# A change to a kernel

A Trainium2 kernel in Tile for eight cores. Each change is traced through the code before it is run; then its result is given, and at the end why.

## The inputs

From the reference program:

~~~python
D_MODEL = 1024
BATCH = 1
SEQ = 1024
DEPTH = 2
HEAD_DIM = 64
D_ATTN = D_MODEL // 2
ATTN_HEADS = D_ATTN // HEAD_DIM
Q_BLOCK = 128
D_CONV = D_MODEL // 4
CONV_K = 3
D_POOL = D_MODEL // 4
POOL_WINDOWS = (2, 4, 8, 16)
POOL_GROUPS = len(POOL_WINDOWS)
POOL_GROUP_DIM = D_POOL // POOL_GROUPS
POOL_OUT_DIM = D_MODEL // POOL_GROUPS
N_BRANCHES = 3
D_FF = -(-8 * D_MODEL // (3 * 256)) * 256
EPS = 1e-6
IN_SIZES = (D_ATTN, D_ATTN, D_ATTN, ATTN_HEADS, D_CONV, D_CONV, D_CONV, D_POOL, N_BRANCHES * D_MODEL)
D_IN = sum(IN_SIZES)
IN_SPLITS = tuple(int(v) for v in np.cumsum(IN_SIZES)[:-1])
kernel_name = "fox_conv_pool_gated_hybrid"
_drawn_inputs = setup_float32
def setup_float32(seed: int = 0) -> dict:
    key = jax.random.key(0)
    ks = jax.random.split(key, 16)
    nrm = lambda k, shape, fan_in: jax.random.normal(k, shape, jnp.float32) * (fan_in ** -0.5)
    return {
        "x": jax.random.normal(ks[0], (BATCH, SEQ, D_MODEL), jnp.float32),
        "norm_mix_g": 1.0 + 0.02 * jax.random.normal(ks[1], (DEPTH, D_MODEL), jnp.float32),
        "w_in": nrm(ks[2], (DEPTH, D_MODEL, D_IN), D_MODEL),
        "forget_b": jax.random.uniform(ks[3], (DEPTH, ATTN_HEADS), jnp.float32, 2.0, 5.0),
        "q_norm_g": 1.0 + 0.02 * jax.random.normal(ks[4], (DEPTH, HEAD_DIM), jnp.float32),
        "k_norm_g": 1.0 + 0.02 * jax.random.normal(ks[5], (DEPTH, HEAD_DIM), jnp.float32),
        "w_attn_out": nrm(ks[6], (DEPTH, D_ATTN, D_MODEL), D_ATTN),
        "conv_w": nrm(ks[7], (DEPTH, CONV_K, D_CONV), CONV_K),
        "w_conv_out": nrm(ks[8], (DEPTH, D_CONV, D_MODEL), D_CONV),
        "pool_w": nrm(ks[9], (DEPTH, POOL_GROUPS, POOL_GROUP_DIM, POOL_OUT_DIM), POOL_GROUP_DIM),
        "pool_scale": 1.0 + 0.1 * jax.random.normal(ks[10], (DEPTH, D_MODEL), jnp.float32),
        "w_o": nrm(ks[11], (DEPTH, D_MODEL, D_MODEL), D_MODEL),
        "norm_ffn_g": 1.0 + 0.02 * jax.random.normal(ks[12], (DEPTH, D_MODEL), jnp.float32),
        "w_ffn_in": nrm(ks[13], (DEPTH, D_MODEL, 2 * D_FF), D_MODEL),
        "w_ffn_out": nrm(ks[14], (DEPTH, D_FF, D_MODEL), D_FF),
    }
def setup_float32(seed=0):
    import zlib
    import numpy as np
    out = dict(_drawn_inputs(seed))
    spreads = {}
    factors = {'q_norm_g': 8.0, 'k_norm_g': 8.0, 'norm_ffn_g': 3.173}
    for name, (base, spread) in spreads.items():
        noise = np.random.default_rng([zlib.crc32(name.encode()), seed]).standard_normal(out[name].shape)
        drawn = base * np.exp(spread * noise) if base else spread * noise
        out[name] = __import__('jax').numpy.asarray(drawn.astype(out[name].dtype))
    for name, factor in factors.items():
        out[name] = (out[name] * factor).astype(out[name].dtype)
    return out
def setup_inputs():
    return {k: jnp.asarray(v).astype(jnp.bfloat16) for k, v in setup_float32(0).items()}
~~~

## The kernel

This version passes the check below. Parts that the changes do not touch are left out, as marked.

~~~python
import numpy as np
import ml_dtypes
from concourse import mybir
import concourse.bass as bass
BF = mybir.dt.bfloat16
F32 = mybir.dt.float32
FH = mybir.dt.float16
I32 = mybir.dt.int32
AF = mybir.ActivationFunctionType
ALU = mybir.AluOpType
AX = mybir.AxisListType
EPS = 1e-6
# ... lines 13 to 19 left out
def _consts():
    i = np.arange(128)
    ident = np.eye(128)
    triu = (i[:, None] <= i[None, :]).astype(np.float64)
# ... lines 24 to 28 left out
    ones = np.ones((128, 128))
    base = np.concatenate([ident, triu, sh1, sh2, co1, co2, mask, ones], axis=1)
    bands = np.zeros((8, 128, 384))
    for core in range(8):
# ... lines 33 to 38 left out
        first = np.where((d >= 0) & (d < w), 1.0 / cnt, 0.0) - ident
        bands[core] = np.concatenate([cur, prev, first], axis=1)
    return base.astype(ml_dtypes.bfloat16), bands.astype(ml_dtypes.bfloat16)
def kernel(tc, ins, outs):
# ... lines 43 to 50 left out
    W = es.enter_context(tc.sbuf_pool(name="w", bufs=1))
    P = es.enter_context(tc.sbuf_pool(name="p", bufs=1))
    PS = es.enter_context(tc.psum_pool(name="ps", bufs=1))
    pid = nc.sync.partition_id()
    dma = nc.sync.dma_start
    last_pe = [None]
    def matmul(*a, **k):
        last_pe[0] = nc.tensor.matmul(*a, **k)
        return last_pe[0]
    def transpose(*a):
        last_pe[0] = nc.tensor.transpose(*a)
        return last_pe[0]
    def bank(name, dt=F32):
        return PS.tile([128, 512 if dt == F32 else 1024], dt, name=name, tag="b", bufs=8)
    pend = deque()
# ... lines 66 to 82 stand in the diff
    cbv = base_d[:, :].rearrange("p (a b) -> p a b", a=8)
    nc.scalar.dma_start(out=CB[:, 0, :], in_=cbv[:, 0, :])
    ident, triu, sh1, sh2, co1, co2, maskn, ones = [CB[:, i, :] for i in range(8)]
    gvec = W.tile([128, 4, 8], BF, name="gvec")
    def load_g(i):
        src = ins["norm_mix_g" if i < 2 else "norm_ffn_g"][i % 2].rearrange("(k p) -> p k", p=128)
        return nc.scalar.dma_start(out=gvec[:, i, :], in_=src)
    load_g(0)
    nc.scalar.dma_start(out=CB[:, 1:8, :], in_=cbv[:, 1:8, :])
    wt = {}
    bands = W.tile([128, 3, 128], BF, name="bands")
    def load_weights(l, which):
# ... lines 95 to 154 stand in the diff
            src = ins["w_ffn_out"][l].rearrange("(r q) d -> r q d", q=352)
# ... lines 156 to 167 stand in the diff
    for c in range(2):
        nc.gpsimd.memset(actp[c][96:128, 2], 0.0)
    Zt = [W.tile([128, 5, 32], BF, name=f"Z{c}") for c in range(2)]
    nc.gpsimd.memset(Zt[0][:, 0, :], 0.0)
    def exchange(dst, src, stream, **pat):
        with tc.collective(replica_groups=GROUPS, shared_outs=[dst], sems=1, stream=stream) as cc:
            (recv,) = cc.sems
            inc = cc.remote_dma_broadcast_einops(dst, src, remote_sem=recv, **pat)
            cc.wait_inc(recv, inc, acquire=[dst])
            return cc.last_trigger
    def allgather(dst, src, stream):
        return exchange(dst, src, stream, repeat="R p f -> S p R f")
    def alltoall(dst, src, stream):
        return exchange(dst, src, stream, rearrange="R p S f -> S p R f")
    hT, NS = {}, {}
    MAGIC = float(0x5F3759DF + 0x40000000 - 0x400000)
# ... lines 184 to 188 left out
        for _ in range(2):
# ... lines 190 to 192 left out
    def gather_h(c, h):
        H = P.tile([128, 8, 512], FH, name="H", tag=f"H{c}")
        trig = allgather(H[:], h[:].rearrange("p k t -> p (k t)"), f"s{c}")
        hT[c] = H[:].rearrange("p r (k t) -> p r k t", k=8)
        return trig
    def update_norm(c, gi, pos, scale):
        x = xT[c]
        sq = P.tile([128, 8, 64], BF, name="sq", tag=f"sq{c}")
        xg = P.tile([128, 8, 64], F32, name="xg", tag=f"xg{c}")
        for hf in range(2):
            hs = slice(4 * hf, 4 * hf + 4)
# ... lines 204 to 210 stand in the diff
        sq, xg = NS[c]
        ps = bank("nps")
        for k in range(8):
            matmul(ps[:, 0:64], ones, sq[:, k, :], start=(k == 0), stop=(k == 7))
        w = P.tile([128, 64], F32, name="nv", tag=f"nv{c}")
        y = P.tile([128, 64], F32, name="ny", tag=f"ny{c}")
        t = P.tile([128, 64], F32, name="nt", tag=f"nt{c}")
        nc.vector.tensor_scalar(out=w[:], in0=ps[:, 0:64], scalar1=-0.5 / 1024, scalar2=-0.5 * EPS,
                                op0=ALU.mult, op1=ALU.add)
        rsqrt_neghalf(w[:], y[:], t[:])
# ... lines 221 to 287 stand in the diff
        cw = wt["cw", l]
# ... lines 289 to 304 stand in the diff
            ps = bank("pg")
# ... lines 306 to 312 stand in the diff
            alltoall(RXg[c][:].rearrange("p r j t -> p r (j t)"), gp[:].rearrange("p r j t -> p r (j t)"), f"s{c}")
    def G_small(c, l):
        T = Tt[c]
        ZJ = Ut[c, "z"]
        smf = wt["smf", l]
# ... lines 318 to 325 stand in the diff
        pt = bank("pqk", FH)
        qn = QN[c]
        for t in range(4):
            transpose(pt[:, t * 128:(t + 1) * 128], qn[:, 2 * t:2 * t + 2, :].rearrange("p a d -> p (a d)"), idh[:])
        nc.scalar.activation(qaug[0:64, sl], pt[0:64, 0:512], AF.Copy)
        nc.vector.tensor_scalar(out=kaug[0:64, sl], in0=pt[64:128, 0:512], scalar1=smf[64:128, 0:1], scalar2=None,
                                op0=ALU.mult)
# ... lines 333 to 413 stand in the diff
    def M_pre(c):
        RP = RXp[c]
# ... lines 416 to 427 stand in the diff
            M_pre(c)
        Ak, Uk, Dk, mgs = MS[c]
        RG = RXg[c]
        if True:
            ycp, ya = bank("ycp"), bank("ya")
            for mm_ in range(4):
                m = hf * 4 + mm_
                o = slice(256 + mm_ * 64, 320 + mm_ * 64)
                matmul(ycp[:, o], wt["p", l][:, m // 2, (m % 2) * 128:(m % 2) * 128 + 128], Dk[:, m // 2, :],
                       start=True, stop=True)
            for mm_ in range(4):
                m = hf * 4 + mm_
                o = slice(mm_ * 64, mm_ * 64 + 64)
                for k in range(2):
                    matmul(ycp[:, o], wt["c", l][:, k, m * 128:(m + 1) * 128], Uk[:, k, :], start=(k == 0), stop=(k == 1))
            for mm_ in range(4):
                m = hf * 4 + mm_
                o = slice(mm_ * 64, mm_ * 64 + 64)
                for k in range(4):
                    matmul(ya[:, o], wt["a", l][:, k, m * 128:(m + 1) * 128], Ak[:, k, :], start=(k == 0), stop=(k == 3))
            hs = slice(4 * hf, 4 * hf + 4)
            ms = [P.tile([128, 4, 64], BF, name=f"m{b}", tag=f"m{b}", bufs=2) for b in range(3)]
            mg = P.tile([128, 4, 64], BF, name="mg", tag=f"mg{c}{hf}")
            srcs = (ya[:, 0:256], ycp[:, 0:256], ycp[:, 256:512])
            for b in (2, 1, 0):
                nc.vector.scalar_tensor_tensor(out=ms[b][:], in0=RG[:, hs, b, :], scalar=1.0,
                                               in1=srcs[b].rearrange("p (m t) -> p m t", m=4), op0=ALU.add, op1=ALU.mult)
                if b == 1:
# ... lines 456 to 462 stand in the diff
        for hf in range(2):
            for m in range(8):
                for k in range(4):
                    matmul(pos[m // 4][:, (m % 4) * 64:(m % 4) * 64 + 64],
                           wt["o", l][:, hf * 4 + k, m * 128:(m + 1) * 128], mgs[hf][:, k, :],
# ... lines 468 to 474 stand in the diff
        H = hT[c]
        n = 128 if j < 2 else 96
        js = slice(j * 128, j * 128 + n)
        if h == 0:
            FB[c] = [bank("pgt")]
        else:
            FB[c].append(bank("pup"))
        ps = FB[c][h]
        if True:
# ... lines 484 to 490 stand in the diff
            th = P.tile([128, 512], BF, name="th", tag="th", bufs=2)
            nc.scalar.activation(th[0:n], pg[0:n], AF.Tanh, scale=0.5)
            s = P.tile([128, 512], F32, name="s", tag="s", bufs=2)
            nc.vector.scalar_tensor_tensor(out=s[0:n], in0=th[0:n], scalar=1.0, in1=pg[0:n], op0=ALU.add, op1=ALU.mult)
            nc.vector.scalar_tensor_tensor(out=actp[c][0:n, j, :, :], in0=s[0:n].rearrange("p (s t) -> p s t", s=8),
                                           scalar=0.5, in1=pu[0:n].rearrange("p (s t) -> p s t", s=8),
                                           op0=ALU.mult, op1=ALU.mult)
# ... lines 498 to 504 stand in the diff
        n = 128 if j < 2 else 96
        for m in range(8):
            for r in range(8):
                matmul(pfs[m // 4][:, (m % 4) * 64:(m % 4) * 64 + 64], wt["fo", l][0:n, r, j, m * 128:(m + 1) * 128],
# ... lines 509 to 515 stand in the diff
            update_norm(c, 1, pfs, 1.0)
    def final(c, h, pf):
        xb = P.tile([128, 4, 64], BF, name="xb", tag=f"xb{c}{h}")
        nc.vector.tensor_tensor(out=xb[:], in0=pf[:, 0:256].rearrange("p (m t) -> p m t", m=4),
                                in1=xT[c][:, 4 * h:4 * h + 4], op=ALU.add)
        pt = bank("po", BF)
        for k in range(4):
            q = k // 2
            transpose(pt[q * 64:q * 64 + 64, (k % 2) * 128:(k % 2) * 128 + 128], xb[:, k, :], ident)
        fo = P.tile([128, 256], BF, name="fo", tag=f"fo{c}{h}")
        nc.vector.tensor_copy(fo[:], pt[:, 0:256])
        if h == 0:
            FINS[c] = P.tile([128, 2, 8, 256], BF, name="FIN", tag=f"H{c}")
        FIN = FINS[c][:, h]
        allgather(FIN, fo[:], f"s{c}")
        for q in range(2):
            eng = nc.sync if q == 0 else nc.scalar
            f0 = h * 512 + q * 256
            eng.dma_start(out=out[0, c * 512:(c + 1) * 512, f0:f0 + 256].rearrange("(r t) f -> t r f", t=64),
                          in_=FINS[c][q * 64:q * 64 + 64, h])
# ... lines 536 to 554 stand in the diff
    for k in range(8):
        transpose(pt0[:, k * 128:(k + 1) * 128], X0[:, k * 128:(k + 1) * 128], ident)
# ... lines 557 to 654 stand in the diff
~~~

## The check

Each version is built for the chip and then run in the instruction-level simulator with its race detector on. The run must end, and the outputs must be finite and agree with the reference within bounds. A version can fail by a data race, a semaphore race, a deadlock, NaN or inf, wrong values, a read of memory that it has not written, or a refusal by the build. The simulator fills memory that was never written with NaN and refuses most reads of bytes that still belong to an earlier tile. Tile gives a tile its slot at its first write; tiles of one tag take their slots in the order in which the code first writes them, while other ready work may be reordered; a deadlock over slots is found when the kernel is built.

## Change 1, to the kernel above

~~~diff
--- before.py
+++ after.py
@@ -66,17 +66,24 @@
     def after(inst, on):
         tc.add_manual_dep(inst.ins, on.ins.name,
                           mybir.DependencyInfo(mybir.DependencyClass.Sync, mybir.DependencyReason.DATA), reason="pace")
-    def pace(n=1):
-        for _ in range(n):
-            if not pend:
-                return
-            i = pend.popleft()()
+    budget = [0.0]
+    PE_SHARE = 0.6
+    def pace(us):
+        if not pend:
+            budget[0] = 0.0
+            return
+        budget[0] += us * PE_SHARE
+        while pend and budget[0] >= pend[0][0]:
+            cost, fn = pend.popleft()
+            budget[0] -= cost
+            i = fn()
             if last_pe[0] is not None:
                 after(i, last_pe[0])
     def flush():
         while pend:
-            pend.popleft()()
-    X0 = P.tile([128, 1024], BF, name="X0", tag="E", bufs=2)
+            pend.popleft()[1]()
+    XS = P.tile([128, 4096], BF, name="XS", tag="EB")
+    X0 = XS[:, 0:1024]
     for c in range(2):
         dma(out=X0[c * 64:(c + 1) * 64, :], in_=ins["x"][0, bass.ds(pid * 64 + c * 512, 64), :])
     CB = W.tile([128, 8, 128], BF, name="CB")
@@ -95,60 +102,60 @@
         wi = ins["w_in"]
         def cols(off, n):
             return wi[l, :, bass.ds(pid * n + off, n)].rearrange("(k p) f -> p k f", p=128)
-        def q(**kw):
-            pend.append(lambda: dma(**kw))
+        def q(us, **kw):
+            pend.append((us, lambda: dma(**kw)))
         if which == "tok":
             t = W.tile([128, 8, 321], BF, name=f"wtok{l}", tag="wtok")
             sm = W.tile([128, 4], BF, name=f"sm{l}", tag="sm")
             cw = W.tile([128, 3, 32], BF, name=f"cw{l}", tag="cw")
             smf = W.tile([128, 2], F32, name=f"smf{l}", tag="smf")
             for j in range(3):
-                q(out=t[:, :, j * 64:(j + 1) * 64], in_=cols(512 * j, 64))
+                q(0.73, out=t[:, :, j * 64:(j + 1) * 64], in_=cols(512 * j, 64))
             for j in range(4):
-                q(out=t[:, :, 192 + 32 * j:224 + 32 * j], in_=cols(1544 + 256 * j, 32))
-            q(out=t[:, :, 320:321], in_=cols(1536, 1))
-            q(out=sm[64:128, 0:1], in_=ins["q_norm_g"][l].rearrange("(p o) -> p o", o=1))
-            q(out=sm[64:128, 1:2], in_=ins["k_norm_g"][l].rearrange("(p o) -> p o", o=1))
-            q(out=sm[:, 2:3], in_=ins["forget_b"][l:l + 1, :].broadcast_to([128, 1]))
+                q(0.45, out=t[:, :, 192 + 32 * j:224 + 32 * j], in_=cols(1544 + 256 * j, 32))
+            q(0.45, out=t[:, :, 320:321], in_=cols(1536, 1))
+            q(0.05, out=sm[64:128, 0:1], in_=ins["q_norm_g"][l].rearrange("(p o) -> p o", o=1))
+            q(0.05, out=sm[64:128, 1:2], in_=ins["k_norm_g"][l].rearrange("(p o) -> p o", o=1))
+            q(0.05, out=sm[:, 2:3], in_=ins["forget_b"][l:l + 1, :].broadcast_to([128, 1]))
             def fin():
                 i = dma(out=cw[:], in_=ins["conv_w"][l:l + 1].broadcast_to([128, 3, 32]))
                 nc.vector.scalar_tensor_tensor(out=smf[64:128, 0:1], in0=sm[64:128, 0:1], scalar=0.125,
                                                in1=sm[64:128, 1:2], op0=ALU.mult, op1=ALU.mult)
                 nc.vector.tensor_copy(smf[:, 1:2], sm[:, 2:3])
                 return i
-            pend.append(fin)
+            pend.append((0.2, fin))
             wt["tok", l], wt["cw", l], wt["smf", l] = t, cw, smf
         elif which == "gate":
             t = W.tile([128, 3, 8, 128], BF, name=f"wg{l}", tag="wg")
             for b in range(3):
-                q(out=t[:, b], in_=cols(2568 + 1024 * b, 128))
+                q(1.5, out=t[:, b], in_=cols(2568 + 1024 * b, 128))
             wt["gate", l] = t
         elif which == "mix":
             pw = W.tile([64, 4, 256], BF, name=f"pw{l}", tag="pw")
-            sc = P.tile([64, 1024], BF, name=f"psc{l}", tag="ET", bufs=2)
+            sc = W.tile([64, 1024], BF, name=f"psc{l}", tag="psc")
             cv = W.tile([128, 2, 1024], BF, name=f"wc{l}", tag="wc")
             a = W.tile([128, 4, 1024], BF, name=f"wa{l}", tag="wa")
             o = W.tile([128, 8, 1024], BF, name=f"wo{l}", tag="wo")
-            q(out=pw[:], in_=ins["pool_w"][l].rearrange("g p f -> p g f"))
+            q(0.4, out=pw[:], in_=ins["pool_w"][l].rearrange("g p f -> p g f"))
             def fin():
                 i = dma(out=sc[:], in_=ins["pool_scale"][l:l + 1, :].broadcast_to([64, 1024]))
                 nc.vector.tensor_tensor(out=pw[:], in0=pw[:], in1=sc[:].rearrange("p (g f) -> p g f", g=4), op=ALU.mult)
                 return i
-            pend.append(fin)
-            q(out=cv[:], in_=ins["w_conv_out"][l].rearrange("(k p) f -> p k f", p=128))
+            pend.append((0.2, fin))
+            q(1.5, out=cv[:], in_=ins["w_conv_out"][l].rearrange("(k p) f -> p k f", p=128))
             wa = ins["w_attn_out"][l].rearrange("(k p) f -> p k f", p=128)
             for k in range(0, 4, 2):
-                q(out=a[:, k:k + 2], in_=wa[:, k:k + 2])
+                q(1.5, out=a[:, k:k + 2], in_=wa[:, k:k + 2])
             wo = ins["w_o"][l].rearrange("(k p) f -> p k f", p=128)
             for k in range(0, 8, 2):
-                q(out=o[:, k:k + 2], in_=wo[:, k:k + 2])
+                q(1.5, out=o[:, k:k + 2], in_=wo[:, k:k + 2])
             wt["a", l], wt["c", l], wt["p", l], wt["o", l] = a, cv, pw, o
         elif which == "fi":
             t = W.tile([128, 8, 2, 352], BF, name=f"wfi{l}", tag="wfi")
             for h in range(2):
                 src = ins["w_ffn_in"][l, :, bass.ds(pid * 352 + 2816 * h, 352)].rearrange("(k p) f -> p k f", p=128)
                 for k in range(0, 8, 4):
-                    q(out=t[:, k:k + 4, h, :], in_=src[:, k:k + 4])
+                    q(1.1, out=t[:, k:k + 4, h, :], in_=src[:, k:k + 4])
             wt["fi", l] = t
         elif which == "fo":
             t = W.tile([128, 8, 3, 1024], BF, name=f"wfo{l}", tag="wfo")
@@ -156,12 +163,18 @@
             for r in range(0, 8, 2):
                 for j in range(3):
                     n = 128 if j < 2 else 96
-                    q(out=t[0:n, r:r + 2, j, :], in_=src[r:r + 2, j * 128:j * 128 + n, :].rearrange("r p d -> p r d"))
+                    q(1.5, out=t[0:n, r:r + 2, j, :], in_=src[r:r + 2, j * 128:j * 128 + n, :].rearrange("r p d -> p r d"))
             wt["fo", l] = t
     xT = [W.tile([128, 8, 64], F32, name=f"xT{c}") for c in range(2)]
-    kaug = W.tile([66, 1024], FH, name="kaug")
-    qaug = W.tile([66, 1024], FH, name="qaug")
+    kaug = W.tile([98, 1024], FH, name="kaug")
+    qaug = W.tile([98, 1024], FH, name="qaug")
+    Tt = [W.tile([128, 4, 256], BF, name=f"T{c}") for c in range(2)]
+    nc.gpsimd.memset(qaug[64:96, :], 0.0)
     nc.gpsimd.memset(qaug[64:66, :], 32.0)
+    nc.gpsimd.memset(kaug[64:96, :], 0.0)
+    nc.gpsimd.memset(kaug[96:98, :], -32.0)
+    for c in range(2):
+        nc.gpsimd.memset(Tt[c][:, :, 0:64], 1.0)
     idh = W.tile([128, 128], FH, name="idh")
     nc.vector.tensor_copy(idh[:], ident)
     actp = [W.tile([128, 3, 8, 64], BF, name=f"actp{c}") for c in range(2)]
@@ -204,7 +217,7 @@
             nc.vector.scalar_tensor_tensor(out=x[:, hs], in0=pos[hf][:, 0:256].rearrange("p (m t) -> p m t", m=4),
                                            scalar=scale, in1=x[:, hs], op0=ALU.mult, op1=ALU.add)
             nc.scalar.activation(sq[:, hs], x[:, hs], AF.Square)
-        nc.vector.tensor_tensor(out=xg[:], in0=x[:], in1=gvec[:, gi, :].unsqueeze(2).broadcast_to([128, 8, 64]),
+        nc.gpsimd.tensor_tensor(out=xg[:], in0=x[:], in1=gvec[:, gi, :].unsqueeze(2).broadcast_to([128, 8, 64]),
                                 op=ALU.mult)
         NS[c] = (sq, xg)
     def norm_rest(c):
@@ -221,67 +234,69 @@
         h = P.tile([128, 8, 64], FH, name="h", tag=f"h{c}")
         nc.vector.tensor_tensor(out=h[:], in0=xg[:], in1=y[:].unsqueeze(1).broadcast_to([128, 8, 64]), op=ALU.mult)
         return gather_h(c, h)
-    Tt, tot, RXg, RXp, Ut, QN = {}, {}, {}, {}, {}, {}
+    RXg, RXp, Ut, QN = {}, {}, {}, {}
     QKt = {}
     def P_tile(c, l, t):
         H = hT[c]
         wtok, smf = wt["tok", l], wt["smf", l]
         if t == 0:
-            Tt[c] = P.tile([128, 4, 192], BF, name=f"T{c}{l}", tag=f"T{c}")
-            QKt[c] = (P.tile([128, 4, 128], F32, name="QK", tag="QK"), P.tile([128, 4], F32, name="zf", tag=f"zf{c}"))
+            QKt[c] = (P.tile([128, 4, 128], F32, name="QK", tag=f"QK{c}"), P.tile([128, 4], F32, name="zf", tag=f"zf{c}"),
+                      P.tile([128, 8], F32, name="ssq", tag=f"ssq{c}"))
         T = Tt[c]
-        QK, zf = QKt[c]
-        if True:
-            ps = bank("ptok")
-            for k in range(8):
-                for hf in range(2):
-                    matmul(ps[hf * 64:hf * 64 + 64, 0:321], H[:, 2 * t + hf, k, :], wtok[:, k, :],
-                           start=(k == 0), stop=(k == 7))
-            nc.scalar.activation(T[:, t, :], ps[:, 128:320], AF.Copy)
-            nc.vector.tensor_copy(QK[:, t, :], ps[:, 0:128])
-            nc.vector.tensor_scalar(out=zf[:, t:t + 1], in0=ps[:, 320:321], scalar1=smf[:, 1:2], scalar2=None, op0=ALU.add)
-            pace()
-        if t == 3:
-            P_post(c)
-    def P_post(c):
-        QK, zf = QKt[c]
-        sq = P.tile([128, 8, 64], F32, name="qksq", tag="qksq")
+        QK, zf, ssq = QKt[c]
+        ps = bank("ptok")
+        for k in range(8):
+            for hf in range(2):
+                matmul(ps[hf * 64:hf * 64 + 64, 0:321], H[:, 2 * t + hf, k, :], wtok[:, k, :],
+                       start=(k == 0), stop=(k == 7))
+        jk = P.tile([128, 64], BF, name="jk", tag="jk", bufs=2)
+        for a in range(2):
+            nc.scalar.activation(jk[:], ps[:, a * 64:a * 64 + 64], AF.Square, accum_out=ssq[:, 2 * t + a:2 * t + a + 1])
+        nc.vector.tensor_scalar(out=zf[:, t:t + 1], in0=ps[:, 320:321], scalar1=smf[:, 1:2], scalar2=None, op0=ALU.add)
+        nc.vector.tensor_copy(QK[:, t, :], ps[:, 0:128])
+        nc.scalar.activation(T[:, t, 64:256], ps[:, 128:320], AF.Copy)
+        pace(1.43)
+    def P_post(c, l):
+        QK, zf, ssq = QKt[c]
         qk = QK[:].rearrange("p t (a d) -> p t a d", a=2)
-        nc.vector.tensor_tensor(out=sq[:].rearrange("p (t a) d -> p t a d", a=2), in0=qk, in1=qk, op=ALU.mult)
-        cmb = P.tile([128, 12], F32, name="cmb", tag=f"cmb{c}")
-        nc.vector.reduce_sum(cmb[:, 0:8], sq[:], axis=AX.X)
-        nc.vector.tensor_scalar(out=cmb[:, 0:8], in0=cmb[:, 0:8], scalar1=1.0 / 64, scalar2=EPS, op0=ALU.mult, op1=ALU.add)
-        az = P.tile([128, 8], F32, name="az", tag=f"az{c}")
-        nc.scalar.activation(az[:, 0:4], zf[:], AF.Abs)
-        nc.scalar.activation(az[:, 0:4], az[:, 0:4], AF.Exp, scale=-1.0)
-        nc.vector.tensor_scalar(out=cmb[:, 8:12], in0=az[:, 0:4], scalar1=1.0, scalar2=None, op0=ALU.add)
-        nc.vector.tensor_scalar(out=az[:, 4:8], in0=zf[:], scalar1=-1.0, scalar2=0.0, op0=ALU.mult, op1=ALU.max)
-        lg = P.tile([128, 12], F32, name="lg", tag=f"lg{c}")
-        nc.scalar.activation(lg[:], cmb[:], AF.Ln)
-        rq = P.tile([128, 8], F32, name="rq", tag=f"rq{c}")
-        nc.scalar.activation(rq[:], lg[:, 0:8], AF.Exp, scale=-0.5)
+        V = nc.vector
+        az = P.tile([128, 8, 4], F32, name="az", tag=f"az{c}")
+        rq = P.tile([128, 3, 8], F32, name="rq", tag=f"rq{c}")
+        hl = P.tile([128, 2, 4], BF, name="hl", tag=f"hl{c}")
+        y, t = rq[:, 1, :], rq[:, 2, :]
+        V.scalar_tensor_tensor(out=az[:, 0, :], in0=zf[:], scalar=-1.0, in1=zf[:], op0=ALU.mult, op1=ALU.max)
+        V.tensor_scalar(out=rq[:, 0, :], in0=ssq[:], scalar1=-0.5 / 64, scalar2=-0.5 * EPS, op0=ALU.mult, op1=ALU.add)
+        w = rq[:, 0, :]
+        e, u, y0, E, a, b, g = [az[:, i, :] for i in range(1, 8)]
+        nc.scalar.activation(e, az[:, 0, :], AF.Exp, scale=-1.0)
+        V.tensor_scalar(out=y.bitcast(I32), in0=w.bitcast(I32), scalar1=1, scalar2=None, op0=ALU.logical_shift_right)
+        V.tensor_scalar(out=g, in0=zf[:], scalar1=-1.0, scalar2=0.0, op0=ALU.mult, op1=ALU.max)
+        V.tensor_scalar(out=y.bitcast(I32), in0=y.bitcast(I32), scalar1=-1.0, scalar2=MAGIC, op0=ALU.mult, op1=ALU.add)
+        V.tensor_scalar(out=u, in0=e, scalar1=-0.307, scalar2=1.0, op0=ALU.mult, op1=ALU.add)
+        V.tensor_tensor(out=t, in0=y, in1=y, op=ALU.mult)
+        V.tensor_tensor(out=y0, in0=u, in1=e, op=ALU.mult)
+        V.tensor_tensor(out=t, in0=t, in1=w, op=ALU.mult)
+        nc.scalar.activation(E, y0, AF.Exp)
+        V.scalar_tensor_tensor(out=y, in0=t, scalar=1.5, in1=y, op0=ALU.add, op1=ALU.mult)
+        V.tensor_tensor(out=t, in0=y, in1=y, op=ALU.mult)
+        V.scalar_tensor_tensor(out=b, in0=e, scalar=1.0, in1=E, op0=ALU.add, op1=ALU.add)
+        V.scalar_tensor_tensor(out=a, in0=e, scalar=1.0, in1=E, op0=ALU.add, op1=ALU.subtract)
+        V.tensor_tensor(out=t, in0=t, in1=w, op=ALU.mult)
+        V.reciprocal(b, b)
+        V.scalar_tensor_tensor(out=y, in0=t, scalar=1.5, in1=y, op0=ALU.add, op1=ALU.mult)
+        V.tensor_tensor(out=a, in0=a, in1=b, op=ALU.mult)
+        V.tensor_tensor(out=y0, in0=y0, in1=g, op=ALU.add)
         qn = P.tile([128, 8, 64], FH, name="qn", tag=f"qn{c}")
-        nc.vector.tensor_tensor(out=qn[:].rearrange("p (t a) d -> p t a d", a=2), in0=qk,
-                                in1=rq[:].rearrange("p (t a) -> p t a", a=2).unsqueeze(3).broadcast_to([128, 4, 2, 64]),
-                                op=ALU.mult)
+        V.tensor_tensor(out=qn[:].rearrange("p (t a) d -> p t a d", a=2), in0=qk,
+                        in1=y.rearrange("p (t a) -> p t a", a=2).unsqueeze(3).broadcast_to([128, 4, 2, 64]),
+                        op=ALU.mult)
+        V.scalar_tensor_tensor(out=y0, in0=a, scalar=2.0, in1=y0, op0=ALU.mult, op1=ALU.add)
+        V.tensor_copy(hl[:, 0, :], y0)
+        V.tensor_tensor(out=hl[:, 1, :], in0=y0, in1=hl[:, 0, :], op=ALU.subtract)
         QN[c] = qn
-        pre = P.tile([128, 5], F32, name="pre", tag=f"pre{c}")
-        nl = P.tile([128, 4], F32, name="nl", tag=f"nl{c}")
-        nc.vector.tensor_tensor(out=nl[:], in0=lg[:, 8:12], in1=az[:, 4:8], op=ALU.add)
-        if c == 0:
-            nc.vector.memset(pre[:, 0:1], 0.0)
-        else:
-            nc.vector.tensor_copy(pre[:, 0:1], tot[0][:, 4:5])
-        for t in range(4):
-            nc.vector.tensor_tensor(out=pre[:, t + 1:t + 2], in0=pre[:, t:t + 1], in1=nl[:, t:t + 1], op=ALU.add)
-        tot[c] = pre
-        hl = P.tile([128, 4, 4], BF, name="hl", tag=f"hl{c}")
-        nc.vector.tensor_copy(hl[:, 0, :], nl[:])
-        nc.vector.tensor_tensor(out=hl[:, 1, :], in0=nl[:], in1=hl[:, 0, :], op=ALU.subtract)
-        nc.vector.tensor_copy(hl[:, 2, :], pre[:, 0:4])
-        nc.vector.tensor_tensor(out=hl[:, 3, :], in0=pre[:, 0:4], in1=hl[:, 2, :], op=ALU.subtract)
         cc = P.tile([128, 4, 2], FH, name="cc", tag=f"cc{c}")
         Ut[c, "c"] = (hl, cc)
+        G_conv(c, l)
     GP = {}
     def G_conv(c, l):
         T = Tt[c]
@@ -289,16 +304,15 @@
         Z = Zt[c]
         if c == 1:
             nc.gpsimd.tensor_copy(Z[:, 0, :], Zt[0][:, 4, :])
-        nc.vector.tensor_tensor(out=Z[:, 1:5, :], in0=T[:, :, 64:96], in1=T[:, :, 128:160], op=ALU.mult)
+        nc.gpsimd.tensor_tensor(out=Z[:, 1:5, :], in0=T[:, :, 128:160], in1=T[:, :, 192:224], op=ALU.mult)
         ZJ = P.tile([128, 3, 5, 32], BF, name="ZJ", tag=f"ZJ{c}")
         for j in range(3):
-            nc.vector.tensor_tensor(out=ZJ[:, j], in0=Z[:], in1=cw[:, j, :].unsqueeze(1).broadcast_to([128, 5, 32]),
+            nc.gpsimd.tensor_tensor(out=ZJ[:, j], in0=Z[:], in1=cw[:, j, :].unsqueeze(1).broadcast_to([128, 5, 32]),
                                     op=ALU.mult)
         Ut[c, "z"] = ZJ
     def gate(c, l, b):
         H = hT[c]
         if b == 0:
-            G_conv(c, l)
             GP[c] = P.tile([128, 8, 3, 64], BF, name="gp", tag=f"gp{c}")
         gp = GP[c]
         if True:
@@ -306,7 +320,7 @@
             for k in range(8):
                 matmul(ps[:], wt["gate", l][:, b, k, :], H[:, :, k, :], start=(k == 0), stop=(k == 7))
                 if k == 4:
-                    pace()
+                    pace(2.1)
             nc.scalar.activation(gp[:, :, b, :], ps[:].rearrange("p (s t) -> p s t", s=8), AF.Tanh, scale=0.5)
         if b == 2:
             RXg[c] = P.tile([128, 8, 3, 64], BF, name="RXg", tag=f"RX{c}")
@@ -318,8 +332,17 @@
         sl = slice(c * 512, (c + 1) * 512)
         hl, cc = Ut[c, "c"]
         pc = bank("pc")
-        for i, m in enumerate((triu, triu, ones, ones)):
-            matmul(pc[:, 0:4], m, hl[:, i, :], start=(i == 0), stop=(i == 3))
+        terms = [(pc[:, 0:4], triu, hl[:, i, :]) for i in range(2)]
+        for t in range(3):
+            for i in range(2):
+                terms.append((pc[:, t + 1:4], ones, hl[:, i, t:t + 1].broadcast_to([128, 3 - t])))
+        if c == 1:
+            hla = Ut[0, "c"][0]
+            for t in range(4):
+                for i in range(2):
+                    terms.append((pc[:, 0:4], ones, hla[:, i, t:t + 1].broadcast_to([128, 4])))
+        for i, (o, m, r_) in enumerate(terms):
+            matmul(o, m, r_, start=(i == 0), stop=(i == len(terms) - 1))
         nc.vector.tensor_scalar(out=cc[:, :, 0], in0=pc[:, 0:4], scalar1=1.0 / 32, scalar2=None, op0=ALU.mult)
         nc.vector.scalar_tensor_tensor(out=cc[:, :, 1], in0=pc[:, 0:4], scalar=1.0 / 32, in1=cc[:, :, 0],
                                        op0=ALU.mult, op1=ALU.subtract)
@@ -333,81 +356,90 @@
         pr = bank("pr")
         for t in range(4):
             matmul(pr[64:66, t * 128:(t + 1) * 128], cc[:, t, :], idh[:], start=True, stop=True)
-        nc.vector.tensor_copy(kaug[64:66, sl], pr[64:66, :])
+        nc.scalar.activation(kaug[64:66, sl], pr[64:66, :], AF.Copy)
         pz = bank("pz")
         terms = [(ident, 2, 1), (sh1, 1, 1), (co1, 1, 0), (sh2, 0, 1), (co2, 0, 0)]
         for i, (m, j, o) in enumerate(terms):
             matmul(pz[:, 0:128], m, ZJ[:, j, o:o + 4, :].rearrange("p t d -> p (t d)"), start=(i == 0), stop=(i == 4))
         U = P.tile([128, 4, 32], BF, name="U", tag=f"U{c}")
-        nc.vector.tensor_tensor(out=U[:], in0=pz[:, 0:128].rearrange("p (t d) -> p t d", t=4), in1=T[:, :, 96:128],
+        nc.vector.tensor_tensor(out=U[:], in0=pz[:, 0:128].rearrange("p (t d) -> p t d", t=4), in1=T[:, :, 160:192],
                                 op=ALU.mult)
         Ut[c] = U
-    TS, PP = {}, {}
+    TS, PP, MX, PAY = {}, {}, {}, {}
     def T_S(c, t):
-        if True:
+        np_ = c + 1
+        if t == 0:
+            MX[c] = P.tile([128, 4, 2], F32, name="mx", tag=f"mx{c}")
+        mx = MX[c]
+        g = c * 4 + t
+        for i in range(np_):
+            n = (t + 1) * 128 if i == c else 512
+            S = bank("S")
+            last = i == c
+            matmul(S[:, 0:n], qaug[0:66, g * 128:(g + 1) * 128], kaug[0:66, 512 * i:512 * i + n], start=True, stop=not last)
+            if last:
+                matmul(S[:, n - 128:n], ident, maskn, start=False, stop=True)
+            nc.vector.reduce_max(mx[:, t, i:i + 1], S[:, 0:n], axis=AX.X)
+        if t < 3:
+            return
+        if c == 1:
+            nc.vector.tensor_tensor(out=mx[:, :, 0], in0=mx[:, :, 0], in1=mx[:, :, 1], op=ALU.max)
+        mh = P.tile([128, 4, 2], FH, name="mh", tag=f"mh{c}")
+        nc.vector.tensor_scalar(out=mh[:, :, 0], in0=mx[:, :, 0], scalar1=1.0 / 32, scalar2=None, op0=ALU.mult)
+        nc.vector.scalar_tensor_tensor(out=mh[:, :, 1], in0=mx[:, :, 0], scalar=1.0 / 32, in1=mh[:, :, 0],
+                                       op0=ALU.mult, op1=ALU.subtract)
+        MX[c] = mh
+    def T_mT(c):
+        mh = MX[c]
+        sl = slice(c * 512, (c + 1) * 512)
+        pm = bank("pm")
+        for t in range(4):
+            matmul(pm[96:98, t * 128:(t + 1) * 128], mh[:, t, :], idh[:], start=True, stop=True)
+        nc.scalar.activation(qaug[96:98, sl], pm[96:98, :], AF.Copy)
+    def T_ST(c, blocks):
+        if blocks[0] == 0:
+            TS[c] = P.tile([128, 8, 512], FH, name="EB", tag="EB")
+        EB = TS[c]
+        for b in blocks:
+            q0 = max(0, b - 4 * c) * 128
+            S = bank("ST")
+            diag = b >= 4 * c
+            matmul(S[:, q0:512], kaug[:, b * 128:(b + 1) * 128], qaug[:, c * 512 + q0:c * 512 + 512],
+                   start=True, stop=not diag)
+            if diag:
+                matmul(S[:, q0:q0 + 128], maskn, ident, start=False, stop=True)
+            nc.scalar.activation(EB[:, b, q0:512], S[:, q0:512], AF.Exp)
+    def T_side(c):
+        T, U = Tt[c], Ut[c]
+        pp = bank("pside")
+        for t in range(4):
             g = c * 4 + t
-            L = (g + 1) * 128
-            np_ = 1 if L <= 512 else 2
-            mx = P.tile([128, 2], F32, name="mx", tag="mx", bufs=4)
-            E = P.tile([128, 1024], FH, name="E", tag="E", bufs=2)
-            sm = P.tile([128, 2], F32, name="sume", tag="sume", bufs=4)
-            Ss = []
-            for i in range(np_):
-                n = min(512, L - 512 * i)
-                S = bank("S")
-                Ss.append((S, n))
-                last = i == np_ - 1
-                matmul(S[:, 0:n], qaug[:, g * 128:(g + 1) * 128], kaug[:, 512 * i:512 * i + n], start=True, stop=not last)
-                if last:
-                    matmul(S[:, n - 128:n], ident, maskn, start=False, stop=True)
-                nc.vector.reduce_max(mx[:, i:i + 1], S[:, 0:n], axis=AX.X, negate=True)
-            if np_ == 2:
-                nc.vector.tensor_tensor(out=mx[:, 0:1], in0=mx[:, 0:1], in1=mx[:, 1:2], op=ALU.min)
-            for i, (S, n) in enumerate(Ss):
-                nc.scalar.activation(E[:, 512 * i:512 * i + n], S[:, 0:n], AF.Exp, bias=mx[:, 0:1], accum_out=sm[:, i:i + 1])
-            if np_ == 2:
-                nc.vector.tensor_tensor(out=sm[:, 0:1], in0=sm[:, 0:1], in1=sm[:, 1:2], op=ALU.add)
-            nc.vector.reciprocal(sm[:, 0:1], sm[:, 0:1])
-            nc.vector.tensor_scalar(out=E[:, 0:L], in0=E[:, 0:L], scalar1=sm[:, 0:1], scalar2=None, op0=ALU.mult)
-            TS[c, t] = E
-    def T_tr(c, t):
-        if True:
-            g = c * 4 + t
-            L = (g + 1) * 128
-            E = TS[c, t]
-            pt = bank("pt", FH)
-            for b in range(g + 1):
-                transpose(pt[:, b * 128:(b + 1) * 128], E[:, b * 128:(b + 1) * 128], idh[:])
-            ET = P.tile([128, 1024], FH, name="ET", tag="ET", bufs=2)
-            TS[c, t] = ET
-            if (c, t) in ((0, 0), (0, 1), (0, 2), (0, 3)):
-                nc.vector.tensor_copy(ET[:, 0:L], pt[:, 0:L])
+            ts = slice(t * 128, (t + 1) * 128)
+            matmul(pp[0:32, ts], U[:, t, :], ident, start=True, stop=True)
+            if g == 0:
+                matmul(pp[32:64, ts], T[:, 0, 224:256], bands[:, 2, :], start=True, stop=True)
             else:
-                nc.scalar.activation(ET[:, 0:L], pt[:, 0:L], AF.Copy)
-    def T_pv(c, t):
-        T, U = Tt[c], Ut[c]
-        if t == 0:
+                pv = Tt[(g - 1) // 4][:, (g - 1) % 4, 224:256]
+                matmul(pp[32:64, ts], T[:, t, 224:256], bands[:, 0, :], start=True, stop=False)
+                matmul(pp[32:64, ts], pv, bands[:, 1, :], start=False, stop=True)
+        PAY[c] = P.tile([128, 8, 64], BF, name="pa", tag=f"pa{c}")
+        nc.scalar.activation(PAY[c][0:64], pp[0:64].rearrange("p (s t) -> p s t", s=8), AF.Copy)
+    def T_pv(c, blocks):
+        nb = 4 * c + 4
+        if blocks[0] == 0:
             PP[c] = bank("ppay")
         pp = PP[c]
-        if True:
-            g = c * 4 + t
-            ET = TS[c, t]
-            ts = slice(t * 128, (t + 1) * 128)
-            for b in range(g + 1):
-                matmul(pp[0:64, ts], Tt[b // 4][:, b % 4, 0:64], ET[:, b * 128:(b + 1) * 128],
-                       start=(b == 0), stop=(b == g))
-            matmul(pp[64:96, ts], U[:, t, :], ident, start=True, stop=True)
-            if g == 0:
-                matmul(pp[96:128, ts], T[:, 0, 160:192], bands[:, 2, :], start=True, stop=True)
-            else:
-                pv = Tt[(g - 1) // 4][:, (g - 1) % 4, 160:192]
-                matmul(pp[96:128, ts], T[:, t, 160:192], bands[:, 0, :], start=True, stop=False)
-                matmul(pp[96:128, ts], pv, bands[:, 1, :], start=False, stop=True)
-            pace()
-        if t < 3:
+        EB = TS[c]
+        for b in blocks:
+            q0 = max(0, b - 4 * c) * 128
+            matmul(pp[:, q0:512], Tt[b // 4][:, b % 4, 0:128], EB[:, b, q0:512], start=(b == 0), stop=(b == nb - 1))
+        if blocks[-1] != nb - 1:
             return
-        pa = P.tile([128, 8, 64], BF, name="pa", tag=f"pa{c}")
-        nc.vector.tensor_copy(pa[:], pp[:].rearrange("p (s t) -> p s t", s=8))
+        pa = PAY[c]
+        rc = P.tile([128, 512], F32, name="rc", tag="s", bufs=2)
+        nc.vector.reciprocal(rc[64:128, :], pp[0:64, :])
+        nc.vector.tensor_tensor(out=pa[64:128], in0=pp[64:128, :].rearrange("p (s t) -> p s t", s=8),
+                                in1=rc[64:128, :].rearrange("p (s t) -> p s t", s=8), op=ALU.mult)
         RXp[c] = P.tile([128, 8, 64], BF, name="RXp", tag=f"RXp{c}")
         alltoall(RXp[c][:], pa[:], f"s{c}")
     MS = {}
@@ -416,12 +448,12 @@
         Ak = P.tile([128, 4, 64], BF, name="Ak", tag=f"Ak{c}")
         Uk = P.tile([128, 2, 64], BF, name="Uk", tag=f"Uk{c}")
         Dk = P.tile([64, 4, 64], BF, name="Dk", tag=f"Dk{c}")
-        nc.vector.tensor_copy(Dk[0:32], RP[96:128, 0::2, :])
-        nc.vector.tensor_copy(Dk[32:64], RP[96:128, 1::2, :])
+        nc.vector.tensor_copy(Dk[0:32], RP[32:64, 0::2, :])
+        nc.vector.tensor_copy(Dk[32:64], RP[32:64, 1::2, :])
         for r in range(4):
-            nc.scalar.activation(Uk[32 * r:32 * r + 32], RP[64:96, r::4, :], AF.Copy)
-        nc.vector.tensor_copy(Ak[0:64], RP[0:64, 0::2, :])
-        nc.vector.tensor_copy(Ak[64:128], RP[0:64, 1::2, :])
+            nc.scalar.activation(Uk[32 * r:32 * r + 32], RP[0:32, r::4, :], AF.Copy)
+        nc.vector.tensor_copy(Ak[0:64], RP[64:128, 0::2, :])
+        nc.vector.tensor_copy(Ak[64:128], RP[64:128, 1::2, :])
         MS[c] = (Ak, Uk, Dk, [])
     def M_y(c, l, hf):
         if hf == 0:
@@ -456,7 +488,7 @@
                     nc.vector.tensor_tensor(out=ms[2][:], in0=ms[2][:], in1=ms[1][:], op=ALU.add)
             nc.vector.tensor_tensor(out=mg[:], in0=ms[0][:], in1=ms[2][:], op=ALU.add)
             mgs.append(mg)
-            pace()
+            pace(0.93)
     def M_o(c, l):
         mgs = MS[c][3]
         pos = [bank("po0"), bank("po1")]
@@ -468,7 +500,7 @@
                            start=(hf == 0 and k == 0 and m % 4 == 0),
                            stop=(hf == 1 and k == 3 and m % 4 == 3))
         update_norm(c, 2 + l, pos, 0.5)
-        pace()
+        pace(2.1)
     RF, FINS = {}, {}
     FB = {}
     def F_half(c, l, j, h):
@@ -484,7 +516,7 @@
             if True:
                 for k in range(8):
                     matmul(ps[0:n, :], wt["fi", l][:, k, h, js], H[:, :, k, :], start=(k == 0), stop=(k == 7))
-                pace()
+                pace(2.1)
             if h == 0:
                 return
             pg, pu = FB[c]
@@ -498,7 +530,7 @@
         RF[c, j] = P.tile([128, 8, 64], BF, name="RF", tag=f"RF{c}{j}")
         alltoall(RF[c, j][:], actp[c][:, j], f"s{c}")
     OB = {}
-    def O_part(c, l, j):
+    def O_part(c, l, j, mid=None):
         if j == 0:
             OB[c] = [bank("pf0"), bank("pf1")]
         pfs = OB[c]
@@ -509,7 +541,9 @@
                        RF[c, j][0:n, r, :], start=(j == 0 and r == 0 and m % 4 == 0),
                        stop=(j == 2 and r == 7 and m % 4 == 3))
             if m % 2:
-                pace()
+                pace(0.52)
+            if m == 3 and mid is not None:
+                mid()
             if j == 2 and l == 1 and m % 4 == 3:
                 final(c, m // 4, pfs[m // 4])
         if j == 2 and l == 0:
@@ -536,19 +570,19 @@
     load_weights(0, "tok")
     flush()
     ss = P.tile([128, 4], F32, name="ss", tag="ss")
-    junk = P.tile([128, 1024], BF, name="junk", tag="ET", bufs=2)
-    nc.scalar.activation(junk[:], X0[:], AF.Square, accum_out=ss[:, 0:1])
+    nc.scalar.activation(XS[:, 1024:2048], X0, AF.Square, accum_out=ss[:, 0:1])
     nc.vector.tensor_scalar(out=ss[:, 1:2], in0=ss[:, 0:1], scalar1=-0.5 / 1024, scalar2=-0.5 * EPS, op0=ALU.mult, op1=ALU.add)
     rsqrt_neghalf(ss[:, 1:2], ss[:, 2:3], ss[:, 3:4])
-    XN = P.tile([128, 1024], FH, name="XN", tag="E", bufs=2)
-    nc.vector.tensor_scalar(out=XN[:], in0=X0[:], scalar1=ss[:, 2:3], scalar2=None, op0=ALU.mult)
-    ptn = bank("ptn", FH)
-    for k in range(8):
-        transpose(ptn[:, k * 128:(k + 1) * 128], XN[:, k * 128:(k + 1) * 128], idh[:])
+    dg = P.tile([128, 128], FH, name="dg", tag="dg")
+    nc.vector.tensor_scalar(out=dg[:], in0=ident, scalar1=ss[:, 2:3], scalar2=None, op0=ALU.mult)
     trig = None
     for c in range(2):
+        r_ = slice(c * 64, c * 64 + 64)
+        ptn = bank(f"ptn{c}")
+        for k in range(8):
+            matmul(ptn[:, k * 64:(k + 1) * 64], X0[r_, k * 128:(k + 1) * 128], dg[r_, r_], start=True, stop=True)
         h = P.tile([128, 8, 64], FH, name="h", tag=f"h{c}")
-        nc.vector.tensor_tensor(out=h[:], in0=ptn[:].rearrange("p (k t) -> p k t", k=8)[:, :, c * 64:(c + 1) * 64],
+        nc.vector.tensor_tensor(out=h[:], in0=ptn[:].rearrange("p (k t) -> p k t", k=8),
                                 in1=gvec[:, 0, :].unsqueeze(2).broadcast_to([128, 8, 64]), op=ALU.mult)
         trig = gather_h(c, h)
     pt0 = bank("px0", BF)
@@ -557,98 +591,140 @@
     for c in range(2):
         nc.scalar.activation(xT[c][:], pt0[:].rearrange("p (k t) -> p k t", k=8)[:, :, c * 64:(c + 1) * 64], AF.Copy)
     load_weights(0, "gate")
-    first = pend.popleft()()
+    first = pend.popleft()[1]()
     after(first, trig)
     for _ in range(2):
-        pend.popleft()()
+        pend.popleft()[1]()
     dma(out=bands[:], in_=bands_d[bass.ds(pid, 1), :, :].rearrange("o p (a b) -> p (o a) b", a=3))
     for i in range(1, 4):
         src = ins["norm_mix_g" if i < 2 else "norm_ffn_g"][i % 2].rearrange("(k p) -> p k", p=128)
         dma(out=gvec[:, i, :], in_=src)
     load_weights(0, "mix")
     load_weights(0, "fi")
+    load_weights(0, "fo")
     A, B = 0, 1
-    def P_all(c, l):
-        for t in range(4):
-            P_tile(c, l, t)
     sched = tc.manual_schedule(engines={mybir.EngineType.PE})
     sched.__enter__()
-    P_all(A, 0)
+    for t in range(4):
+        P_tile(A, 0, t)
+    P_post(A, 0)
     for l in range(2):
-        gate(A, l, 0)
-        if l == 1:
-            norm_rest(B)
-        gate(A, l, 1)
-        G_small(A, l)
-        gate(A, l, 2)
-        for t in range(4):
-            T_S(A, t)
-        P_tile(B, l, 0)
-        T_tr(A, 0)
-        T_tr(A, 1)
-        P_tile(B, l, 1)
-        T_pv(A, 0)
-        T_pv(A, 1)
-        T_tr(A, 2)
-        P_tile(B, l, 2)
-        T_pv(A, 2)
-        T_tr(A, 3)
-        P_tile(B, l, 3)
-        T_pv(A, 3)
-        flush()
-        load_weights(l, "fo")
-        gate(B, l, 0)
-        gate(B, l, 1)
-        M_y(A, l, 0)
-        M_y(A, l, 1)
-        G_small(B, l)
-        T_S(B, 0)
-        M_o(A, l)
-        T_S(B, 1)
-        gate(B, l, 2)
-        norm_rest(A)
-        T_tr(B, 0)
-        T_S(B, 2)
-        T_pv(B, 0)
-        T_tr(B, 1)
-        T_S(B, 3)
-        T_pv(B, 1)
-        T_tr(B, 2)
-        T_pv(B, 2)
-        T_tr(B, 3)
-        T_pv(B, 3)
-        F_half(A, l, 0, 0)
-        F_half(A, l, 0, 1)
-        M_y(B, l, 0)
-        M_y(B, l, 1)
-        F_half(A, l, 1, 0)
-        F_half(A, l, 1, 1)
-        M_o(B, l)
-        F_half(A, l, 2, 0)
-        norm_rest(B)
-        F_half(A, l, 2, 1)
-        flush()
         if l == 0:
+            gate(A, l, 0)
+            P_tile(B, l, 0)
+            G_small(A, l)
+            P_tile(B, l, 1)
+            for t in range(4):
+                T_S(A, t)
+            P_tile(B, l, 2)
+            T_mT(A)
+            T_side(A)
+            P_tile(B, l, 3)
+            T_ST(A, range(4))
+            gate(A, l, 1)
+            T_pv(A, range(4))
+            P_post(B, l)
+            gate(A, l, 2)
+            gate(B, l, 0)
+            G_small(B, l)
+            M_y(A, l, 0)
+            M_y(A, l, 1)
+            T_S(B, 0)
+            T_S(B, 1)
+            gate(B, l, 1)
+            M_o(A, l)
+            T_S(B, 2)
+            T_S(B, 3)
+            T_side(B)
+            norm_rest(A)
+            gate(B, l, 2)
             load_weights(1, "tok")
             load_weights(1, "gate")
-        O_part(A, l, 0)
-        O_part(A, l, 1)
-        O_part(A, l, 2)
-        F_half(B, l, 0, 0)
-        if l == 0:
+            T_mT(B)
+            T_ST(B, range(4))
+            T_ST(B, range(4, 8))
+            T_pv(B, range(4))
+            T_pv(B, range(4, 8))
+            F_half(A, l, 0, 0)
+            F_half(A, l, 0, 1)
+            F_half(A, l, 1, 0)
+            M_y(B, l, 0)
+            M_y(B, l, 1)
+            F_half(A, l, 1, 1)
+            M_o(B, l)
+            load_weights(1, "mix")
+            F_half(A, l, 2, 0)
+            norm_rest(B)
+            F_half(A, l, 2, 1)
+            O_part(A, l, 0)
+            O_part(A, l, 1)
+            F_half(B, l, 0, 0)
+            O_part(A, l, 2)
+            F_half(B, l, 0, 1)
             norm_rest(A)
-        F_half(B, l, 0, 1)
-        F_half(B, l, 1, 0)
-        F_half(B, l, 1, 1)
-        F_half(B, l, 2, 0)
-        F_half(B, l, 2, 1)
-        flush()
-        if l == 0:
-            load_weights(1, "mix")
+            F_half(B, l, 1, 0)
+            F_half(B, l, 1, 1)
+            F_half(B, l, 2, 0)
+            F_half(B, l, 2, 1)
             load_weights(1, "fi")
-            P_all(A, 1)
-        O_part(B, l, 0)
-        O_part(B, l, 1)
-        O_part(B, l, 2)
+            for t in range(4):
+                P_tile(A, 1, t)
+            P_post(A, 1)
+        else:
+            O_part(B, 0, 0)
+            G_small(A, l)
+            O_part(B, 0, 1)
+            for t in range(4):
+                T_S(A, t)
+            O_part(B, 0, 2)
+            load_weights(1, "fo")
+            T_mT(A)
+            T_side(A)
+            gate(A, l, 0)
+            norm_rest(B)
+            T_ST(A, range(4))
+            gate(A, l, 1)
+            T_pv(A, range(4))
+            gate(A, l, 2)
+            for t in range(4):
+                P_tile(B, l, t)
+            P_post(B, l)
+            M_y(A, l, 0)
+            M_y(A, l, 1)
+            gate(B, l, 0)
+            M_o(A, l)
+            G_small(B, l)
+            gate(B, l, 1)
+            norm_rest(A)
+            T_S(B, 0)
+            T_S(B, 1)
+            gate(B, l, 2)
+            T_S(B, 2)
+            T_S(B, 3)
+            T_side(B)
+            F_half(A, l, 0, 0)
+            T_mT(B)
+            F_half(A, l, 0, 1)
+            T_ST(B, range(4))
+            F_half(A, l, 1, 0)
+            T_ST(B, range(4, 8))
+            T_pv(B, range(4))
+            F_half(A, l, 1, 1)
+            T_pv(B, range(4, 8))
+            F_half(A, l, 2, 0)
+            F_half(A, l, 2, 1)
+            M_y(B, l, 0)
+            M_y(B, l, 1)
+            flush()
+            O_part(A, l, 0)
+            M_o(B, l)
+            O_part(A, l, 1, mid=lambda: norm_rest(B))
+            O_part(A, l, 2)
+            for j in range(3):
+                F_half(B, l, j, 0)
+                F_half(B, l, j, 1)
+            O_part(B, l, 0)
+            O_part(B, l, 1)
+            O_part(B, l, 2)
     sched.__exit__(None, None, None)
     es.close()
~~~

### Trace

1. Hunks in order.
- `pace` becomes a budget: `budget[0] += us * PE_SHARE`, with `PE_SHARE = 0.6`. Queue entries become `(cost, fn)`. `X0` becomes a view of `XS` (tag `EB`).
- `load_weights` attaches a cost to each transfer; `psc` moves to pool `W`.
- `kaug`/`qaug` grow to 98 rows; `Tt` becomes persistent, 256 wide, with ones in columns 0:64.
- `update_norm` moves `xg` to GpSimd.
- `P_tile`/`P_post`: square sums by `accum_out`, a new softplus, `G_conv` called from `P_post` on GpSimd.
- `G_small`: prefix sums by matmul into bank `pc`.
- Attention: `T_S`, `T_mT`, `T_ST`, `T_side`, `T_pv` with `EB` and transposed scores; payload rows reordered and `M_pre` slices moved.
- `pace` arguments in `M_y`, `M_o`, `F_half`, `O_part`; `O_part` gains `mid`.
- Start-up normalises through `dg`; `load_weights(0, "fo")` is queued early; the schedule is rewritten and all but one loop `flush()` is removed.

2. Augmented rows. `qaug[64:96]` is zeroed, `[64:66]` set to 32, and `[96:98]` written by `T_mT`. `kaug[64:96]` is zeroed, `[64:66]` written by `G_small`, `[96:98]` set to -32. Does `T_ST`, which contracts all 98 rows, read an unwritten row? Each `T_mT(c)` precedes `T_ST(c, ...)`, so columns of half c are filled. The product subtracts 32·(hi+lo) of max/32, which is the row maximum. This closes.

3. Causal mask. `matmul(S[:, q0:q0 + 128], maskn, ident, ...)` yields `maskn.T`, since the Trainium skill's TensorE page gives `lhsT.T @ rhs`. The old form used `ident, maskn` on [query, key]; scores are now [key, query], so the transpose is the right mask. For c=1, b=4, q0=0; b=7, q0=384. `T_pv` reads `EB[:, b, q0:512]`, exactly what the Exp wrote. No unwritten EB column is touched.

4. `T_pv` accumulation. Block 0 has `start=True` over columns 0:512 on all 128 partitions; later blocks write subranges, and the last stops. Columns 0:64 of T are ones, so `pp[0:64]` holds the denominator and `pp[64:128]` the values. The reciprocal lands in `rc[64:128]`, and `pa[64:128]` takes the product. `T_side` fills `pa[0:64]` earlier. `M_pre` reads conv at 0:32, pool at 32:64, attention at 64:128. The layout matches.

5. `pc` in `G_small`. The first term starts columns 0:4; subsequent terms add to subranges. For t=2 the range is `pc[:, 3:4]`, one column. Half B adds four blocks of A, with `hla` kept alive under `Ut[0, "c"]`. Totals agree with an exclusive prefix plus the triangular block.

6. Slots. `XS` takes 4096·2 = 8192 bytes and `EB` 8·512·2 = 8192 bytes, one slot. XS's last readers are the start-up `px0` transposes, ahead of A's EB. A's `T_pv` precedes B's `T_ST` on PE. Bank peak in `T_ST(B)`/`F_half` is about four score banks, `ppay`, `pgt`, `pup`; fewer than eight. No cycle appears.

7. Removed flushes. Weights are now issued only by `pace`. Question: is each transfer issued before the first matmul that reads it? Before the manual schedule the three gate transfers are popped directly. The queue is then mix0, fi0, fo0. Costs: mix0 = 0.4+0.2+1.5+3.0+6.0 = 11.1; fi0 = 4·1.1 = 4.4, cumulative 15.5; fo0 = 12·1.5 = 18, cumulative 33.5.

8. Credits per call at 0.6: `P_tile` 0.858, `gate` 1.26, `M_y` 0.558, `M_o` 1.26, `F_half` 1.26, `O_part` 4·0.312 = 1.248. `T_pv` no longer paces. Running l=0:
- Four `P_tile(A)`, `gate(A,0)`, four `P_tile(B)`: 8.124.
- `gate(A,1)`, `gate(A,2)`, `gate(B,0)`: 11.904. `M_y(A)` needs p, c, a, cumulative 5.1: issued.
- Two `M_y(A)`: 13.02; `gate(B,1)`: 14.28. `M_o(A)` needs 11.1: issued. After it 15.54, then `gate(B,2)` 16.8.
- `F_half(A,0,0,0)` needs 15.5: issued.

9. Continuing. `F_half` (0,0), (0,1), (1,0): 20.58. Two `M_y(B)`: 21.696. `F_half(1,1)`: 22.956. `M_o(B)`: 24.216. `F_half` (2,0), (2,1): 26.736. Cross-check in microseconds: 8·1.43 + 6·2.1 + 4·0.93 + 2·2.1 + 6·2.1 = 44.56; times 0.6 is 26.736. The queue was never empty, so no reset occurred.

10. At `O_part(A, 0, 0)`, (26.736 − 15.5)/1.5 = 7.49, so seven fo0 transfers have been issued. The loops `for r in range(0, 8, 2): for j in range(3)` order them r=0 j=0,1,2; r=2 j=0,1,2; r=4 j=0. The consumer is `for m in range(8): for r in range(8): matmul(..., wt["fo", l][0:n, r, j, m * 128:(m + 1) * 128], ...)`. At m=0, j=0, r=6 and r=7 are read, but the transfer for r=6 j=0 is the tenth, needing 30.5. The first `pace(0.52)` comes only after m=1 and adds 0.312. Thus the reading matmul is traced before the writing DMA exists.

11. Could another line issue it? The old code called `flush()` just before `O_part(A, l, 0)`; the new l=0 branch has none, and the remaining `flush()` is in the l=1 branch. Could dependency tracking repair it? A later DMA is a write after the read, so it is ordered behind it. `wfo` is a one-buffer W tile with no earlier contents, so rows r=6,7 of j=0 were never written.

12. A second shortage: tok1 ends at 33.5 + 4.79 = 38.29. Before `P_tile(A, 1, 0)` the credit is 26.736 + 3·1.248 + 6·1.26 = 38.04. The `forget_b` transfer needs 38.09 and `fin` 38.29, yet `P_tile` reads `smf[:, 1:2]` before its own pace. The layer-1 `smf` is therefore read before any write also.

13. Other operands: GpSimd's `xg`, `Z`, `ZJ` inputs are SBUF, which is legal; the PSUM reads stay on Vector and Scalar. Vector ops use at most one PSUM tensor input. Bank `ptn{c}` holds 8·64 = 512 fp32 columns, one full bank.

14. Forecast: attention and layouts hold, but the credit arithmetic leaves the fo0 tile partly unfilled at its first consumer, with a margin of 3.764 and independent of scheduling. The smf read is a second instance. The expected failure is a read of memory nobody wrote; NaN in the sums would be its consequence, and a build refusal of a never-written tile is the lesser alternative.

Verdict before the run: it reads memory that it has not written, or goes out of bounds (chance of passing: 3 in 100).

### Result

The version read memory that it had not written, or went out of bounds.

~~~text
concourse.bass_interp.WorkerFailure: Worker process crashed during simulation: 2 (exit code 1), 3 (exit code 1), 4 (exit code 1), 5 (exit code 1)
Worker 2 raised RuntimeError: Attempt to read data for sbuf tensor wfo0_225 (id: 38) accessed memory that's uninitialized
(The other workers' errors are in this exception's `raised`, and on stderr.)
~~~

## Trying a fix

Steps 8 to 11 found this: worker 2's `wfo0_225` is the fo0 tile, only seven of twelve transfers issued before `O_part(A, 0, 0)`. Step 12's layer-1 `smf` is the same slip. Repair: one `flush()` before that consumer issues both; raising credits would leave readiness dependent on estimates.

~~~diff
--- before.py
+++ after.py
@@ -657,4 +657,5 @@
             norm_rest(B)
             F_half(A, l, 2, 1)
+            flush()
             O_part(A, l, 0)
             O_part(A, l, 1)
~~~

The flush issues the last five fo0 transfers and all of tok1, gate1 and mix1; the printed users of their old tiles are already traced. Later, fi1 costs 4.4 against 7.176 credits before layer 1's first gate, and fo1, at 18, is all issued by `pace` before the surviving flush. No tile is added. The risk is a fault in layer 1 or a wrong value that the crash hid; the checked layouts and orders make passing likely. Chance of passing: 83 in 100.

The patched version passed the check.

The patched version passed in the simulator; it was not run on a chip. That bears out the repair of `wfo0` and, by the code's order, of layer 1's `smf`, which no run tested alone. The patch cures the fault but gives up pacing for 29 queued entries: five fo0, twelve tok1, three gate1 and nine mix1. Readiness elsewhere still rests on credit: with l=0, `F_half(A, l, 0, 1)` is the first reader of the last fi0 transfers, which need 15.5, and it has 18.06.

## Why change 1 failed

Tile takes its dependencies from the order in which the code traces the accesses. It orders a later write behind an earlier read, and nothing brings that write forward. A queued closure is no access until it is popped. Before the change, the `flush()` calls emptied the queue ahead of these readers, whatever `pace` had issued.

A chip would be harmed too, by the code's own order: the matmuls would take whatever bytes SBUF held (not run).

The trace in hindsight. The forecast before the first run was right, and by the real cause. Steps 7 to 11 decided it, and the credit sums and the shortfall of 3.764 recount correctly. One figure in step 8 is wrong: `F_half(A,0,0,0)` has h=0 and reads only the first two fi0 transfers, so it needs 11.1 + 2.2 = 13.3, not 15.5. Step 7's "only by `pace`" leaves out the `flush()` of the l=1 branch, which step 11 names. Neither slip touches the forecast.

Step 12 also recounts: 38.04 of credit against 38.09 for `forget_b` and 38.29 for `fin`, so `smf` of layer 1 would be read too early. The failing run stopped earlier and does not show it. The patched version covers it, since its `flush()` also empties the tok1 entries.

The message settles step 14's alternative: the program was built and failed in simulation. Step 6 estimated its bank peak without a full count.

To carry over. When loads queued as closures are issued by a credit and the flushes before their consumers go, add up credit against queued cost at each first read; a load traced after its reader cannot serve it.
